# A change to a kernel

A Trainium2 kernel in Tile for eight cores. Each change is traced through the code before it is run; then its result is given, and at the end why.

## The inputs

From the reference program:

~~~python
D_MODEL = 1024
BATCH = 1
SEQ = 2048
DEPTH = 2
HEAD_DIM = 64
Q_HEADS = 8
KV_HEADS = 2
GROUP = Q_HEADS // KV_HEADS
ATTN_WIDTH = Q_HEADS * HEAD_DIM
KV_WIDTH = KV_HEADS * HEAD_DIM
WINDOW = 128
BLOCK = 128
POOL_WIDTH = D_MODEL - ATTN_WIDTH
POOL_WINDOWS = (2, 4, 8, 16)
POOL_GROUPS = len(POOL_WINDOWS)
POOL_GC = POOL_WIDTH // POOL_GROUPS
EVEN_IN = ATTN_WIDTH + 2 * KV_WIDTH + ATTN_WIDTH + POOL_WIDTH + POOL_WIDTH
EVEN_MIX = ATTN_WIDTH + POOL_WIDTH
CONV_WIDTH = D_MODEL
CONV_K = 31
ODD_IN = 3 * CONV_WIDTH
EPS = 1e-6
NEG = -1e30
N_EVEN = (DEPTH + 1) // 2
N_ODD = DEPTH // 2
kernel_name = "hybrid_swa_pool_conformer_sandwich"
_drawn_inputs = setup_float32
def setup_float32(seed: int = 0) -> dict:
    key = jax.random.key(0)
    ks = jax.random.split(key, 16)
    f32 = jnp.float32
    nrm = lambda k, shape, s: jax.random.normal(k, shape, f32) * s
    return {
        'x': nrm(ks[0], (BATCH, SEQ, D_MODEL), 1.0),
        'pre_norm': 1.0 + nrm(ks[1], (DEPTH, D_MODEL), 0.05),
        'post_norm': 1.0 + nrm(ks[2], (DEPTH, D_MODEL), 0.05),
        'a_w_in': nrm(ks[3], (N_EVEN, D_MODEL, EVEN_IN), D_MODEL ** -0.5),
        'a_sinks': nrm(ks[4], (N_EVEN, Q_HEADS), 0.5),
        'b_pool_w': nrm(ks[5], (N_EVEN, POOL_GROUPS, POOL_GC, POOL_GC), POOL_GC ** -0.5),
        'b_pool_scale': 1.0 + nrm(ks[6], (N_EVEN, POOL_WIDTH), 0.1),
        'ab_w_out': nrm(ks[7], (N_EVEN, EVEN_MIX, D_MODEL), EVEN_MIX ** -0.5),
        'c_w_in': nrm(ks[8], (N_ODD, D_MODEL, ODD_IN), D_MODEL ** -0.5),
        'c_dw_w': nrm(ks[9], (N_ODD, CONV_K, 1, CONV_WIDTH), CONV_K ** -0.5),
        'c_dw_b': nrm(ks[10], (N_ODD, CONV_WIDTH), 0.02),
        'c_ln_g': 1.0 + nrm(ks[11], (N_ODD, CONV_WIDTH), 0.05),
        'c_ln_b': nrm(ks[12], (N_ODD, CONV_WIDTH), 0.02),
        'c_w_out': nrm(ks[13], (N_ODD, CONV_WIDTH, D_MODEL), CONV_WIDTH ** -0.5),
    }
def setup_float32(seed=0):
    import zlib
    import numpy as np
    out = dict(_drawn_inputs(seed))
    spreads = {}
    factors = {'a_sinks': 4.598, 'c_ln_b': 4.863}
    for name, (base, spread) in spreads.items():
        noise = np.random.default_rng([zlib.crc32(name.encode()), seed]).standard_normal(out[name].shape)
        drawn = base * np.exp(spread * noise) if base else spread * noise
        out[name] = __import__('jax').numpy.asarray(drawn.astype(out[name].dtype))
    for name, factor in factors.items():
        out[name] = (out[name] * factor).astype(out[name].dtype)
    return out
def setup_inputs():
    return {k: jnp.asarray(v).astype(jnp.bfloat16) for k, v in setup_float32(0).items()}
~~~

## The kernel

This version passes the check below. Lines that stand in the diff are not repeated here, as marked.

~~~python
import numpy as np
import ml_dtypes
import concourse.bass as bass
import concourse.tile as tile
from concourse import mybir
BF = mybir.dt.bfloat16
F32 = mybir.dt.float32
AF = mybir.ActivationFunctionType
ALU = mybir.AluOpType
AX = mybir.AxisListType
D = 1024
EPS = 1e-6
NEG = -1e30
GROUPS = [list(range(8))]
def input_shard_spec():
    return {}
def _tables():
    bf = ml_dtypes.bfloat16
    ident = np.eye(128, dtype=np.float32)
    q = np.arange(128)[:, None]
    j = np.arange(128)[None, :]
    prev = (j > q)
    dist = np.where(prev, 128 + q - j, q - j).astype(np.float32)
# ... lines 24 to 33 stand in the diff
        percore[c, :, 0] = 1.0 if c > 0 else 0.0
        percore[c, :, 1] = 0.0 if c > 0 else 1.0
        for g, w in enumerate((2, 4, 8, 16)):
# ... lines 37 to 48 stand in the diff
    id_d = nc.inline_tensor(id_np, "k_idf")
# ... lines 50 to 55 stand in the diff
        ps = es.enter_context(tc.psum_pool(name="ps", bufs=8))
        wk = es.enter_context(tc.sbuf_pool(name="wk", bufs=2))
        dp = es.enter_context(tc.tile_pool(name="dp", bufs=1, space=bass.MemoryType.DRAM))
        s0 = ExitStack()
# ... lines 60 to 111 stand in the diff
        V.memset(onesf[:], 1.0)
        nhalf = wp.tile([128, 4], F32, name="nhalf")
        G.memset(nhalf[:], -0.5)
        def rstd_of(ss, n, name):
            r = wk.tile([128, 4], F32, name="rs_" + name, tag="rs" + name)
# ... lines 117 to 157 stand in the diff
        def wcols(w, lo):
            return lambda k: w[:, k, lo:lo + 128]
        def proj_heads(ps_ap, lo, g):
            for k in range(8):
                for b in range(2):
# ... lines 163 to 338 stand in the diff
                    T.matmul(cp[32 * gq:32 * gq + 32, :], cW[:, ct * 4 + gq, i, :], G4[:, ct * 4 + gq, i:i + 256],
# ... lines 340 to 345 stand in the diff
                for ct in range(8):
                    T.matmul(st[:, 2 * t + n:2 * t + n + 1], src[:, ct, t * 128:(t + 1) * 128], ones[:],
                             start=(ct == 0), stop=(ct == 7))
        stv = st[:].rearrange("p (t n) -> p n t", n=2)
        mu = wp.tile([128, 2], F32, name="mu")
        V.tensor_scalar(mu[:], stv[:, 0], 1.0 / D, None, ALU.mult)
        mu2 = wp.tile([128, 2], F32, name="mu2")
        V.tensor_tensor(mu2[:], mu[:], mu[:], ALU.mult)
        var = wp.tile([128, 2], F32, name="var")
        V.scalar_tensor_tensor(var[:], stv[:, 1], 1.0 / D, mu2[:], ALU.mult, ALU.subtract)
        rl = wp.tile([128, 2], F32, name="rl")
        G.tensor_scalar(rl[:], var[:], 0.0, EPS, ALU.max, ALU.add)
# ... lines 358 to 383 stand in the diff
            cc.wait_inc(cc.sems[0], inc, acquire=[ev])
        for rk in range(8):
            nc.sync.dma_start(out=out[0, rk * 256:(rk + 1) * 256, :].rearrange("(t p) d -> p t d", p=128),
                              in_=ev[:, rk, :].rearrange("p (t d) -> p t d", t=2))
~~~

## The check

Each version is built for the chip and then run in the instruction-level simulator with its race detector on. The run must end, and the outputs must be finite and agree with the reference within bounds. A version can fail by a data race, a semaphore race, a deadlock, NaN or inf, wrong values, a read of memory that it has not written, or a refusal by the build. The simulator fills memory that was never written with NaN and refuses most reads of bytes that still belong to an earlier tile. Tile gives a tile its slot at its first write; tiles of one tag take their slots in the order in which the code first writes them, while other ready work may be reordered; a deadlock over slots is found when the kernel is built.

## Change 1, to the kernel above

~~~diff
--- before.py
+++ after.py
@@ -24,10 +24,9 @@
     slopes = 2.0 ** (-8.0 * np.arange(1, 9) / 8)
     bias = np.stack([-s * dist for s in slopes], axis=1).reshape(128, 1024)
     lt = (q <= j).astype(np.float32)
-    ut = (q > j).astype(np.float32)
     m32 = np.tile(np.eye(32, dtype=np.float32), (4, 1))
-    cb = np.concatenate([ident, bias, np.tile(lt, (1, 4)), np.tile(ut, (1, 4)),
-                         prev.astype(np.float32) * NEG, m32], axis=1)
+    ca = np.concatenate([ident, m32], axis=1)
+    cb = np.concatenate([bias, np.tile(lt, (1, 4)), prev.astype(np.float32) * NEG], axis=1)
     pm = np.tile(prev, (1, 4)).astype(np.int16)
     percore = np.zeros((8, 128, 66), np.float32)
     for c in range(8):
@@ -37,12 +36,13 @@
             for t in range(16):
                 cnt = min(w, t + 1) if c == 0 else w
                 percore[c, :, 2 + g * 16 + t] = w / cnt
-    return cb.astype(bf), pm, percore, ident
+    return ca.astype(bf), cb.astype(bf), pm, percore, ident
 def kernel(tc, ins, outs):
     nc = tc.nc
     V, S, G, T = nc.vector, nc.scalar, nc.gpsimd, nc.tensor
     out = outs[0]
-    cb_np, pm_np, pc_np, id_np = _tables()
+    ca_np, cb_np, pm_np, pc_np, id_np = _tables()
+    ca_d = nc.inline_tensor(ca_np, "k_ca")
     cb_d = nc.inline_tensor(cb_np, "k_cb")
     pm_d = nc.inline_tensor(pm_np, "k_pm")
     pc_d = nc.inline_tensor(pc_np, "k_pc")
@@ -50,6 +50,7 @@
     NCB = cb_np.shape[1]
     x = ins["x"]
     pid = nc.partition_id()
+    pidg = G.partition_id()
     from contextlib import ExitStack
     with ExitStack() as es:
         wp = es.enter_context(tc.sbuf_pool(name="wp", bufs=1))
@@ -60,52 +61,57 @@
         l0 = s0.enter_context(tc.sbuf_pool(name="l0", bufs=1))
         def bank(shape, dt=F32):
             return ps.tile(shape, dt, name="bank", tag="bank")
-        xs = l0.tile([128, 3, D], BF, name="xs")
-        nc.sync.dma_start(out=xs[:, 1:3, :], in_=x[0, bass.ds(pid * 256, 256), :].rearrange("(t p) d -> p t d", p=128))
+        wA = l0.tile([128, 8, 2304], BF, name="wA")
+        wO = l0.tile([128, 8, D], BF, name="wO")
+        xs = wp.tile([128, 3, D], BF, name="xs")
+        ca = wp.tile([128, ca_np.shape[1]], BF, name="ca")
+        nc.scalar.dma_start(out=ca[:], in_=ca_d[:, :])
+        ident, m32 = ca[:, 0:128], ca[:, 128:160]
+        rowsA = l0.tile([16, 128], BF, name="rowsA")
+        nc.scalar.dma_start(out=rowsA[:], in_=ins["pre_norm"].rearrange("l (n p) -> (l n) p", p=128))
+        for t in (2, 1):
+            nc.sync.dma_start(out=xs[:, t, :], in_=x[0, bass.ds(pid * 256 + (t - 1) * 128, 128), :])
         nc.sync.dma_start(out=xs[:, 0, :], in_=x[0, bass.ds(((pid + 7) % 8) * 256 + 128, 128), :])
-        cb = wp.tile([128, NCB], BF, name="cb")
+        pc = wp.tile([128, 66], F32, name="pc")
+        nc.scalar.dma_start(out=pc[:], in_=pc_d[bass.ds(pid, 1), :, :].rearrange("o p f -> p (o f)"))
+        dww = wp.tile([31, D], BF, name="dww")
+        nc.scalar.dma_start(out=dww[:], in_=ins["c_dw_w"][0, :, 0, :])
+        cb = l0.tile([128, NCB], BF, name="cb")
         nc.scalar.dma_start(out=cb[:], in_=cb_d[:, :])
-        o = 0
-        ident = cb[:, o:o + 128]; o += 128
-        bias = cb[:, o:o + 1024]; o += 1024
-        ltm = cb[:, o:o + 512]; o += 512
-        utm = cb[:, o:o + 512]; o += 512
-        negp = cb[:, o:o + 128]; o += 128
-        m32 = cb[:, o:o + 32]; o += 32
+        bias = cb[:, 0:1024].rearrange("p (h j) -> p h j", h=8)
+        ltm = cb[:, 1024:1536]
+        negp = cb[:, 1536:1664]
         pmk = l0.tile([128, 512], mybir.dt.int16, name="pmk")
         nc.scalar.dma_start(out=pmk[:], in_=pm_d[:, :])
-        pc = wp.tile([128, 66], F32, name="pc")
-        nc.scalar.dma_start(out=pc[:], in_=pc_d[bass.ds(pid, 1), :, :].rearrange("o p f -> p (o f)"))
-        idf = wp.tile([128, 128], F32, name="idf")
-        nc.scalar.dma_start(out=idf[:], in_=id_d[:, :])
-        rows = l0.tile([44, 128], BF, name="rows")
-        r0 = 0
-        for src, n in ((ins["pre_norm"][0, :], 8), (ins["pre_norm"][1, :], 8), (ins["b_pool_scale"][0, :], 4),
-                       (ins["c_dw_b"][0, :], 8), (ins["c_ln_g"][0, :], 8), (ins["c_ln_b"][0, :], 8)):
-            nc.scalar.dma_start(out=rows[r0:r0 + n, :], in_=src.rearrange("(n p) -> n p", p=128))
-            r0 += n
-        dww = wp.tile([31, D], BF, name="dww")
-        nc.scalar.dma_start(out=dww[:], in_=ins["c_dw_w"][0, :, 0, :])
         sink = wp.tile([128, 8], BF, name="sink")
         nc.scalar.dma_start(out=sink[:], in_=ins["a_sinks"][0:1, :].partition_broadcast(128))
-        pgs = wp.tile([128, 2, D], BF, name="pgs")
-        wA = l0.tile([128, 8, 2304], BF, name="wA")
+        rowsB = l0.tile([28, 128], BF, name="rowsB")
+        r0 = 0
+        for src, n in ((ins["b_pool_scale"][0, :], 4), (ins["c_dw_b"][0, :], 8),
+                       (ins["c_ln_g"][0, :], 8), (ins["c_ln_b"][0, :], 8)):
+            nc.scalar.dma_start(out=rowsB[r0:r0 + n, :], in_=src.rearrange("(n p) -> n p", p=128))
+            r0 += n
         aw = ins["a_w_in"][0].rearrange("(k p) n -> p k n", p=128)
         for lo, hi in ((512, 768), (0, 512), (1280, 1792), (768, 1280), (1792, 2304)):
             nc.sync.dma_start(out=wA[:, :, lo:hi], in_=aw[:, :, lo:hi])
         pw = l0.tile([128, 4, 128], BF, name="pw")
         nc.sync.dma_start(out=pw[:], in_=ins["b_pool_w"][0].rearrange("g c d -> c g d"))
-        wO = l0.tile([128, 8, D], BF, name="wO")
         ow = ins["ab_w_out"][0]
         nc.sync.dma_start(out=wO[0:64, 0:4, :], in_=ow[0:256, :].rearrange("(k p) n -> p k n", p=64))
         nc.sync.dma_start(out=wO[64:128, 0:4, :], in_=ow[256:512, :].rearrange("(k p) n -> p k n", p=64))
         nc.sync.dma_start(out=wO[:, 4:8, :], in_=ow[512:1024, :].rearrange("(k p) n -> p k n", p=128))
+        pgs = wp.tile([128, 2, D], BF, name="pgs")
         for l in range(2):
             nc.sync.dma_start(out=pgs[:, l, :], in_=ins["post_norm"][l:l + 1, :].partition_broadcast(128))
-        wC = wp.tile([128, 8, 3072], BF, name="wC")
+        wab = wp.tile([128, 8, 2048], BF, name="wab")
+        wg = wp.tile([128, 8, 1024], BF, name="wg")
         cw = ins["c_w_in"][0].rearrange("(k p) n -> p k n", p=128)
-        for lo in (1024, 0, 1536, 512, 2048, 2560):
-            nc.sync.dma_start(out=wC[:, :, lo:lo + 512], in_=cw[:, :, lo:lo + 512])
+        for lo in (1024, 0, 1536, 512):
+            nc.sync.dma_start(out=wab[:, :, lo:lo + 512], in_=cw[:, :, lo:lo + 512])
+        nc.sync.dma_start(out=wg[:], in_=cw[:, :, 2048:3072])
+        idf = wp.tile([128, 128], F32, name="idf")
+        nc.sync.dma_start(out=idf[:], in_=id_d[:, :])
+        junk = wp.tile([128, D], BF, name="junk")
         ones = wp.tile([128, 1], BF, name="ones")
         V.memset(ones[:], 1.0)
         onesf = wp.tile([128, 128], F32, name="onesf")
@@ -117,41 +123,28 @@
             G.tensor_scalar(r[:, 0:n], ss, 1.0 / D, EPS, ALU.mult, ALU.add)
             G.tensor_tensor(r[:, 0:n], r[:, 0:n], nhalf[:, 0:n], ALU.pow)
             return r
-        vps = bank([128, 44], BF)
-        T.transpose(vps[:], rows[:], ident[0:44, 0:44])
-        vec = wp.tile([128, 44], F32, name="vec")
-        V.tensor_copy(vec[:], vps[:])
-        g0, g1, psc, dwb, lng, lnb = vec[:, 0:8], vec[:, 8:16], vec[:, 16:20], vec[:, 20:28], vec[:, 28:36], vec[:, 36:44]
-        sinkf = wp.tile([128, 8], F32, name="sinkf")
-        V.tensor_copy(sinkf[:], sink[:])
-        bias0 = l0.tile([128, 8, 128], BF, name="bias0")
-        V.scalar_tensor_tensor(bias0[:], negp.unsqueeze(1).broadcast_to([128, 8, 128]), pc[:, 1:2],
-                               bias.rearrange("p (h j) -> p h j", h=8), ALU.mult, ALU.add)
+        ms = es.enter_context(tc.manual_schedule(engines={mybir.EngineType.PE, mybir.EngineType.Activation,
+                                                          mybir.EngineType.DVE}))
+        vpa = bank([128, 16], BF)
+        T.transpose(vpa[:], rowsA[:], ident[0:16, 0:16])
+        pre = wp.tile([128, 16], F32, name="pre")
+        V.tensor_copy(pre[:], vpa[:])
+        g0, g1 = pre[:, 0:8], pre[:, 8:16]
+        def to_features(xn, gvec, dst, c0):
+            tp = bank([128, 8, 128], BF)
+            for k in range(8):
+                T.transpose(tp[:, k, :], xn[:, k * 128:(k + 1) * 128], ident)
+            V.tensor_tensor(dst[:, 0:5, c0:c0 + 128], tp[:, 0:5], gvec[:, 0:5].unsqueeze(2).broadcast_to([128, 5, 128]), ALU.mult)
+            for k in range(5, 8):
+                S.activation(dst[:, k, c0:c0 + 128], tp[:, k], AF.Copy, scale=gvec[:, k:k + 1])
         hT = l0.tile([128, 8, 384], BF, name="hT")
         ss0 = wp.tile([128, 3], F32, name="ss0")
-        for t in (1, 2, 0):
-            junk = wk.tile([128, D], BF, name="junk", tag="junk")
+        for t in (2, 1, 0):
             S.activation(junk[:], xs[:, t, :], AF.Square, accum_out=ss0[:, t:t + 1])
             r = rstd_of(ss0[:, t:t + 1], 1, "a")
             xn = wk.tile([128, D], BF, name="xn", tag="xn")
             V.tensor_scalar(xn[:], xs[:, t, :], r[:, 0:1], None, ALU.mult)
-            tp = bank([128, 8, 128], BF)
-            for k in range(8):
-                T.transpose(tp[:, k, :], xn[:, k * 128:(k + 1) * 128], ident)
-            V.tensor_tensor(hT[:, :, t * 128:(t + 1) * 128], tp[:], g0.unsqueeze(2).broadcast_to([128, 8, 128]), ALU.mult)
-        wtp = bank([128, 8, 32], BF)
-        for ct in range(8):
-            T.transpose(wtp[:, ct, 0:31], dww[:, ct * 128:(ct + 1) * 128], ident[0:31, 0:31])
-        wT = wp.tile([128, 8, 32], BF, name="wT")
-        V.memset(wT[:], 0.0)
-        V.tensor_scalar(wT[:, :, 0:31], wtp[:, :, 0:31], 0.5, None, ALU.mult)
-        wvp = bank([128, 4, 8, 8])
-        for gq in range(4):
-            for j in range(4):
-                T.matmul(wvp[32 * j:32 * j + 32, gq], ident[:, 32 * gq:32 * gq + 32], wT[:, :, 8 * j:8 * j + 8],
-                         start=True, stop=True)
-        wv = wp.tile([128, 8, 4, 8], BF, name="wv")
-        V.tensor_copy(wv[:], wvp[:].rearrange("p g c i -> p c g i"))
+            to_features(xn, g0, hT, t * 128)
         def proj(ps_ap, w, rhs, c0, n):
             for k in range(8):
                 T.matmul(ps_ap, w(k), rhs[:, k, c0:c0 + n], start=(k == 0), stop=(k == 7))
@@ -163,176 +156,290 @@
                     c = lo + 256 * b + 64 * g
                     T.matmul(ps_ap[64 * b:64 * b + 64], wA[:, k, c:c + 64], hT[:, k, 128:384],
                              start=(k == 0), stop=(k == 7))
+        vs = l0.tile([128, 3, 128], BF, name="vs")
+        vp = bank([128, 3, 128])
+        def vproj(t):
+            for k in range(8):
+                T.matmul(vp[:, t], hT[:, k, t * 128:(t + 1) * 128], wA[:, k, 640:768], start=(k == 0), stop=(k == 7))
+        vproj(2)
+        vproj(1)
+        qT = l0.tile([128, 4, 256], BF, name="qT")
         kT = l0.tile([128, 384], BF, name="kT")
         kp = bank([128, 384])
         proj(kp[:], wcols(wA, 512), hT, 0, 384)
         S.copy(kT[:], kp[:])
-        vs = l0.tile([128, 3, 128], BF, name="vs")
-        vp = bank([128, 3, 128])
-        for t in (1, 2, 0):
-            for k in range(8):
-                T.matmul(vp[:, t], hT[:, k, t * 128:(t + 1) * 128], wA[:, k, 640:768], start=(k == 0), stop=(k == 7))
-        V.tensor_copy(vs[:], vp[:])
-        qT = l0.tile([128, 4, 256], BF, name="qT")
-        for g in range(4):
-            qp = bank([128, 256])
-            proj_heads(qp[:], 0, g)
-            S.mul(qT[:, g], qp[:], 0.125)
+        vproj(0)
+        V.tensor_scalar(vs[:, 0], vp[:, 0], pc[:, 0:1], None, ALU.mult)
+        V.tensor_copy(vs[:, 1:3], vp[:, 1:3])
+        vd = l0.tile([128, 2, 128], BF, name="vd")
+        G.tensor_tensor(vd[:], vs[:, 1:3], vs[:, 0:2], ALU.subtract)
+        for gp in range(2):
+            qp = bank([128, 2, 256])
+            for e in range(2):
+                proj_heads(qp[:, e], 0, 2 * gp + e)
+            if gp == 0:
+                S.mul(qT[:, 0:2], qp[:], 0.125)
+            else:
+                V.tensor_scalar(qT[:, 2:4], qp[:], 0.125, None, ALU.mult)
+        vpb = bank([128, 28], BF)
+        T.transpose(vpb[:], rowsB[:], ident[0:28, 0:28])
+        vec = wp.tile([128, 28], F32, name="vec")
+        V.tensor_copy(vec[:], vpb[:])
+        psc, dwb, lng, lnb = vec[:, 0:4], vec[:, 4:12], vec[:, 12:20], vec[:, 20:28]
+        psh = wp.tile([128, 4], F32, name="psh")
+        V.tensor_scalar(psh[:], psc, 0.5, None, ALU.mult)
+        nsink = wp.tile([128, 8], F32, name="nsink")
+        V.tensor_scalar(nsink[:], sink[:], -1.0, None, ALU.mult)
+        bias0 = l0.tile([128, 8, 128], BF, name="bias0")
+        V.scalar_tensor_tensor(bias0[:], negp.unsqueeze(1).broadcast_to([128, 8, 128]), pc[:, 1:2],
+                               bias, ALU.mult, ALU.add)
+        def score_mm(qb):
+            bk = [[bank([128, 4, 128]), bank([128, 4, 128])] for kv in range(2)]
+            for g in range(4):
+                for n in range(2):
+                    for kv in range(2):
+                        r = slice(64 * kv, 64 * kv + 64)
+                        c0 = 128 + qb * 128 - 128 * n
+                        T.matmul(bk[kv][n][:, g], qT[r, g, qb * 128:qb * 128 + 128], kT[r, c0:c0 + 128], start=True, stop=True)
+            return bk
+        Ps = [l0.tile([128, 8, 128], BF, name="P%d" % i) for i in range(2)]
+        def sm_pv(bk, kv):
+            pv = wk.tile([128, 4, 128], F32, name="pv", tag="ptmp1")
+            S.copy(pv[:], bk[kv][1][:])
+            return pv
+        def sm_max(qb, kv, bk, pv):
+            h = slice(4 * kv, 4 * kv + 4)
+            cur = bk[kv][0]
+            mrg = wk.tile([128, 4, 128], F32, name="mrg", tag="ptmp0")
+            V.copy_predicated(cur[:], pmk[:].rearrange("p (g j) -> p g j", g=4), pv[:])
+            V.tensor_tensor(mrg[:], cur[:], bias0[:, h] if qb == 0 else bias[:, h], ALU.add)
+            nm = wk.tile([128, 4], F32, name="nm", tag="nm")
+            V.tensor_reduce(nm[:], mrg[:], AX.X, ALU.max)
+            V.scalar_tensor_tensor(nm[:], nm[:], -1.0, nsink[:, h], ALU.mult, ALU.min)
+            es_ = wk.tile([128, 4], F32, name="es", tag="es")
+            V.tensor_tensor(es_[:], nm[:], nsink[:, h], ALU.subtract)
+            return mrg, nm, es_
+        def sm_exp(qb, kv, st_):
+            mrg, nm, es_ = st_
+            sm = wk.tile([128, 4], F32, name="sm", tag="sm")
+            for g in range(4):
+                S.activation(Ps[qb][:, 4 * kv + g], mrg[:, g], AF.Exp, bias=nm[:, g:g + 1], accum_out=sm[:, g:g + 1])
+            S.activation(es_[:], es_[:], AF.Exp)
+            return sm
+        def sm_norm(qb, kv, st_, sm):
+            es_ = st_[2]
+            P = Ps[qb][:, 4 * kv:4 * kv + 4]
+            V.tensor_tensor(sm[:], sm[:], es_[:], ALU.add)
+            V.reciprocal(sm[:], sm[:])
+            for g in range(4):
+                V.tensor_scalar(P[:, g], P[:, g], sm[:, g:g + 1], 0.5, ALU.mult, ALU.mult)
         us = l0.tile([128, 4, 272], F32, name="us")
         sga = l0.tile([128, 4, 256], BF, name="sga")
         sgb = l0.tile([128, 4, 256], BF, name="sgb")
-        Pt = []
-        def attn_scores(qb):
-            mrg = wk.tile([128, 8, 128], F32, name="mrg", tag="mrg")
-            rmx = wk.tile([128, 8], F32, name="rmx", tag="rmx")
-            for kv in range(2):
-                r = slice(64 * kv, 64 * kv + 64)
-                cur, prv = bank([128, 4, 128]), bank([128, 4, 128])
-                for g in range(4):
-                    lq = qT[r, g, qb * 128:qb * 128 + 128]
-                    T.matmul(cur[:, g], lq, kT[r, 128 + qb * 128:256 + qb * 128], start=True, stop=True)
-                    T.matmul(prv[:, g], lq, kT[r, qb * 128:128 + qb * 128], start=True, stop=True)
-                pv = wk.tile([128, 4, 128], F32, name="pv", tag="pv")
-                S.copy(pv[:], prv[:])
-                V.copy_predicated(cur[:], pmk[:].rearrange("p (g j) -> p g j", g=4), pv[:])
-                bt = bias0[:, 4 * kv:4 * kv + 4] if qb == 0 else bias.rearrange("p (h j) -> p h j", h=8)[:, 4 * kv:4 * kv + 4]
-                V.tensor_tensor(mrg[:, 4 * kv:4 * kv + 4], cur[:], bt, ALU.add)
-                V.tensor_reduce(rmx[:, 4 * kv:4 * kv + 4], mrg[:, 4 * kv:4 * kv + 4], AX.X, ALU.max)
-            nm = wk.tile([128, 8], F32, name="nm", tag="nm")
-            V.tensor_tensor(nm[:], rmx[:], sinkf[:], ALU.max)
-            V.tensor_scalar(nm[:], nm[:], -1.0, None, ALU.mult)
-            es_ = wk.tile([128, 8], F32, name="es", tag="es")
-            V.tensor_tensor(es_[:], sinkf[:], nm[:], ALU.add)
-            S.activation(es_[:], es_[:], AF.Exp)
-            sm = wk.tile([128, 8], F32, name="sm", tag="sm")
-            P = wk.tile([128, 8, 128], BF, name="P", tag="P")
-            for h in range(8):
-                S.activation(P[:, h], mrg[:, h], AF.Exp, bias=nm[:, h:h + 1], accum_out=sm[:, h:h + 1])
-            V.tensor_tensor(sm[:], sm[:], es_[:], ALU.add)
-            V.reciprocal(sm[:], sm[:])
-            for h in range(8):
-                V.tensor_scalar(P[:, h], P[:, h], sm[:, h:h + 1], None, ALU.mult)
-            return P
         mixT = l0.tile([128, 8, 256], BF, name="mixT")
-        def attn_out(qb, P):
-            ya = bank([128, 4, 128])
-            for kv in range(2):
-                tp = bank([128, 4, 128], BF)
-                for g in range(4):
-                    T.transpose(tp[:, g], P[:, 4 * kv + g], ident)
-                pc_ = wk.tile([128, 512], BF, name="ptc", tag="ptc")
-                pp_ = wk.tile([128, 512], BF, name="ptp", tag="ptp")
-                pa_ = wk.tile([128, 512], BF, name="pta", tag="pta")
-                S.copy(pa_[:], tp[:].rearrange("p g j -> p (g j)"))
-                V.tensor_tensor(pc_[:], pa_[:], ltm, ALU.mult)
-                V.tensor_tensor(pp_[:], pa_[:], utm, ALU.mult)
-                yr = ya[64 * kv:64 * kv + 64].rearrange("p g j -> p (g j)")
-                T.matmul(yr, vs[:, qb + 1, 64 * kv:64 * kv + 64], pc_[:], start=True, stop=False)
-                T.matmul(yr, vs[:, qb, 64 * kv:64 * kv + 64], pp_[:], start=False, stop=True)
-            V.tensor_tensor(mixT[:, 0:4, qb * 128:(qb + 1) * 128], ya[:], sga[:, :, qb * 128:(qb + 1) * 128], ALU.mult)
-        for g in range(4):
+        pooled = l0.tile([128, 4, 256], BF, name="pooled")
+        def u_mm(g):
             up = bank([128, 272])
             proj(up[:], wcols(wA, 1280 + 128 * g), hT, 112, 272)
-            S.copy(us[:, g], up[:])
-        V.tensor_scalar(us[:, :, 0:16], us[:, :, 0:16], pc[:, 0:1], None, ALU.mult)
-        for g in range(4):
-            gp = bank([128, 256])
-            proj_heads(gp[:], 768, g)
-            S.activation(sga[:, g], gp[:], AF.Silu)
-        for g in range(4):
-            gp = bank([128, 256])
-            proj(gp[:], wcols(wA, 1792 + 128 * g), hT, 128, 256)
-            S.activation(sgb[:, g], gp[:], AF.Silu)
-        P0 = attn_scores(0)
-        P1 = attn_scores(1)
-        pooled = l0.tile([128, 4, 256], BF, name="pooled")
-        for g in range(4):
+            return up
+        def pool_sum(g):
+            G.tensor_scalar(us[:, g, 0:16], us[:, g, 0:16], pc[:, 0:1], None, ALU.mult)
             cur, w = us[:, g], 1
             for step in range(g + 1):
                 nx = wk.tile([128, 272], F32, name="pl", tag="pl%d" % (step % 2))
                 lo = 2 * w - 1
                 G.tensor_tensor(nx[:, lo:272], cur[:, lo:272], cur[:, lo - w:272 - w], ALU.add)
                 cur, w = nx, 2 * w
-            V.tensor_tensor(cur[:, 16:32], cur[:, 16:32], pc[:, 2 + 16 * g:18 + 16 * g], ALU.mult)
+            G.tensor_tensor(cur[:, 16:32], cur[:, 16:32], pc[:, 2 + 16 * g:18 + 16 * g], ALU.mult)
             V.scalar_tensor_tensor(pooled[:, g], cur[:, 16:272], 1.0 / w, us[:, g, 16:272], ALU.mult, ALU.subtract)
+        def gate_pair(lo, i, heads):
+            gp = bank([128, 2, 256])
+            for e in range(2):
+                if heads:
+                    proj_heads(gp[:, e], lo, 2 * i + e)
+                else:
+                    proj(gp[:, e], wcols(wA, lo + 128 * (2 * i + e)), hT, 128, 256)
+            return gp
+        def gate_ev(gp, dst, i):
+            th = wk.tile([128, 2, 256], BF, name="tg", tag="tg")
+            S.activation(th[:], gp[:], AF.Tanh, scale=0.5)
+            V.scalar_tensor_tensor(dst[:, 2 * i:2 * i + 2], th[:], 1.0, gp[:], ALU.add, ALU.mult)
+        cW = wp.tile([128, 32, 8, 32], BF, name="cW")
+        wT = l0.tile([128, 8, 32], BF, name="wT")
+        wv = l0.tile([128, 8, 4, 8], BF, name="wv")
+        def build_cw(ct):
+            G.tensor_tensor(cW[:, ct * 4:ct * 4 + 4].rearrange("p g i c -> p (g i) c"),
+                            m32.unsqueeze(1).broadcast_to([128, 32, 32]),
+                            wv[:, ct].rearrange("p g i -> p (g i)").unsqueeze(2).broadcast_to([128, 32, 32]), ALU.mult)
+        wtp = bank([128, 8, 32], BF)
+        for ct in range(8):
+            T.transpose(wtp[:, ct, 0:31], dww[:, ct * 128:(ct + 1) * 128], ident[0:31, 0:31])
+        V.memset(wT[:], 0.0)
+        V.tensor_scalar(wT[:, :, 0:31], wtp[:, :, 0:31], 0.5, None, ALU.mult)
+        wvp = bank([128, 4, 8, 8])
+        for gq in range(4):
+            for j in range(4):
+                T.matmul(wvp[32 * j:32 * j + 32, gq], ident[:, 32 * gq:32 * gq + 32], wT[:, :, 8 * j:8 * j + 8],
+                         start=True, stop=True)
+        V.tensor_copy(wv[:], wvp[:].rearrange("p g c i -> p c g i"))
+        build_cw(0)
+        build_cw(1)
+        b1 = score_mm(1)
+        pv = [sm_pv(b1, 0), sm_pv(b1, 1)]
+        up = [u_mm(0), u_mm(1)]
+        s10 = sm_max(1, 0, b1, pv[0])
+        S.copy(us[:, 0], up[0][:])
+        S.copy(us[:, 1], up[1][:])
+        e10 = sm_exp(1, 0, s10)
+        s11 = sm_max(1, 1, b1, pv[1])
+        pool_sum(0)
+        pool_sum(1)
+        b0 = score_mm(0)
+        p00 = sm_pv(b0, 0)
+        e11 = sm_exp(1, 1, s11)
+        up = [u_mm(2), u_mm(3)]
+        sm_norm(1, 0, s10, e10)
+        s00 = sm_max(0, 0, b0, p00)
+        p01 = sm_pv(b0, 1)
+        S.copy(us[:, 2], up[0][:])
+        S.copy(us[:, 3], up[1][:])
+        pool_sum(2)
+        pool_sum(3)
+        e00 = sm_exp(0, 0, s00)
+        sm_norm(1, 1, s11, e11)
+        s01 = sm_max(0, 1, b0, p01)
+        ga0 = gate_pair(768, 0, True)
+        e01 = sm_exp(0, 1, s01)
+        sm_norm(0, 0, s00, e00)
+        ga1 = gate_pair(768, 1, True)
+        gate_ev(ga0, sga, 0)
+        def att_tr(qb, kv):
+            tp = bank([128, 4, 128], BF)
+            for g in range(4):
+                T.transpose(tp[:, g], Ps[qb][:, 4 * kv + g], ident)
+            pa_ = wk.tile([128, 512], BF, name="pta", tag="pta")
+            S.copy(pa_[:], tp[:].rearrange("p g j -> p (g j)"))
+            pc_ = wk.tile([128, 512], BF, name="ptc", tag="ptc")
+            V.tensor_tensor(pc_[:], pa_[:], ltm, ALU.mult)
+            return pa_, pc_
+        def att_pv(qb, pts):
+            ya = bank([128, 4, 128])
+            for n, w in ((0, vs[:, qb]), (1, vd[:, qb])):
+                for kv in range(2):
+                    yr = ya[64 * kv:64 * kv + 64].rearrange("p g j -> p (g j)")
+                    T.matmul(yr, w[:, 64 * kv:64 * kv + 64], pts[kv][n][:], start=(n == 0), stop=(n == 1))
+            V.tensor_tensor(mixT[:, 0:4, qb * 128:(qb + 1) * 128], ya[:], sga[:, :, qb * 128:(qb + 1) * 128], ALU.mult)
+        t1 = [att_tr(1, 0), att_tr(1, 1)]
+        gate_ev(ga1, sga, 1)
+        gb0 = gate_pair(1792, 0, False)
+        sm_norm(0, 1, s01, e01)
+        att_pv(1, t1)
+        gb1 = gate_pair(1792, 1, False)
+        gate_ev(gb0, sgb, 0)
+        t0 = [att_tr(0, 0), att_tr(0, 1)]
+        gate_ev(gb1, sgb, 1)
+        for g in range(4):
             yp = bank([128, 256])
             T.matmul(yp[:], pw[:, g], pooled[:, g], start=True, stop=True)
-            V.scalar_tensor_tensor(mixT[:, 4 + g], yp[:], psc[:, g:g + 1], sgb[:, g], ALU.mult, ALU.mult)
-        attn_out(0, P0)
-        attn_out(1, P1)
-        def post(l, t, lhs, w, resid, dst):
+            V.scalar_tensor_tensor(mixT[:, 4 + g], yp[:], psh[:, g:g + 1], sgb[:, g], ALU.mult, ALU.mult)
+        for ct in range(2, 8):
+            build_cw(ct)
+        def out_mm(lhs, t, w):
             yp = [bank([128, 512]), bank([128, 512])]
             for n in range(2):
                 for k in range(8):
                     T.matmul(yp[n][:], lhs[:, k, t * 128:(t + 1) * 128], w[:, k, n * 512:(n + 1) * 512],
                              start=(k == 0), stop=(k == 7))
+            return yp
+        def post(l, yp, resid, dst):
             sq = wk.tile([128, 2], F32, name="sq", tag="sq")
+            tmp = [None, None]
             for n in range(2):
-                junk = wk.tile([128, 512], BF, name="junk2", tag="junk2")
-                S.activation(junk[:], yp[n][:], AF.Square, accum_out=sq[:, n:n + 1])
+                S.activation(junk[:, 0:512], yp[n][:], AF.Square, accum_out=sq[:, n:n + 1])
+                tmp[n] = wk.tile([128, 512], F32, name="ptmp", tag="ptmp%d" % n)
+                V.tensor_tensor(tmp[n][:], yp[n][:], pgs[:, l, n * 512:(n + 1) * 512], ALU.mult)
             G.tensor_tensor(sq[:, 0:1], sq[:, 0:1], sq[:, 1:2], ALU.add)
             r = rstd_of(sq[:, 0:1], 1, "p")
+            yield
             for n in range(2):
-                tmp = wk.tile([128, 512], F32, name="ptmp", tag="ptmp")
-                V.scalar_tensor_tensor(tmp[:], yp[n][:], r[:, 0:1], pgs[:, l, n * 512:(n + 1) * 512], ALU.mult, ALU.mult)
-                V.tensor_tensor(dst[:, n * 512:(n + 1) * 512], tmp[:], resid[:, n * 512:(n + 1) * 512], ALU.add)
+                V.scalar_tensor_tensor(dst[:, n * 512:(n + 1) * 512], tmp[n][:], r[:, 0:1],
+                                       resid[:, n * 512:(n + 1) * 512], ALU.mult, ALU.add)
         x1 = wp.tile([128, 2, D], F32, name="x1")
         h1T = wp.tile([128, 8, 256], BF, name="h1T")
-        ss1 = wp.tile([128, 2], F32, name="ss1")
-        for t in range(2):
-            post(0, t, mixT, wO, xs[:, t + 1], x1[:, t])
-            junk = wk.tile([128, D], BF, name="junk", tag="junk")
-            S.activation(junk[:], x1[:, t], AF.Square, accum_out=ss1[:, t:t + 1])
-            r = rstd_of(ss1[:, t:t + 1], 1, "b")
+        ss1 = wp.tile([128, 4], F32, name="ss1")
+        def boundary(t, yp):
+            yield from post(0, yp, xs[:, t + 1], x1[:, t])
+            for n in range(2):
+                S.activation(junk[:, 0:512], x1[:, t, n * 512:(n + 1) * 512], AF.Square,
+                             accum_out=ss1[:, 2 * t + n:2 * t + n + 1])
+            G.tensor_tensor(ss1[:, 2 * t:2 * t + 1], ss1[:, 2 * t:2 * t + 1], ss1[:, 2 * t + 1:2 * t + 2], ALU.add)
+            r = rstd_of(ss1[:, 2 * t:2 * t + 1], 1, "b")
+            yield
             xn = wk.tile([128, D], BF, name="xn", tag="xn")
-            V.tensor_scalar(xn[:], x1[:, t], r[:, 0:1], None, ALU.mult)
-            tp = bank([128, 8, 128], BF)
-            for k in range(8):
-                T.transpose(tp[:, k, :], xn[:, k * 128:(k + 1) * 128], ident)
-            V.tensor_tensor(h1T[:, :, t * 128:(t + 1) * 128], tp[:], g1.unsqueeze(2).broadcast_to([128, 8, 128]), ALU.mult)
+            V.tensor_scalar(xn[:, 0:512], x1[:, t, 0:512], r[:, 0:1], None, ALU.mult)
+            S.activation(xn[:, 512:1024], x1[:, t, 512:1024], AF.Copy, scale=r[:, 0:1])
+            yield
+            to_features(xn, g1, h1T, t * 128)
+        dum = wp.tile([128, 1], F32, name="dum")
+        S.activation(dum[:], onesf[:, 0:1], AF.Silu)
+        bB = boundary(1, out_mm(mixT, 1, wO))
+        next(bB)
+        att_pv(0, t0)
+        next(bB)
+        bA = boundary(0, out_mm(mixT, 0, wO))
+        next(bB)
+        for _ in bB:
+            pass
         s0.close()
         l1 = es.enter_context(tc.sbuf_pool(name="l1", bufs=1, reuse_waits="tile"))
         wD = l1.tile([128, 8, D], BF, name="wD")
         nc.sync.dma_start(out=wD[:], in_=ins["c_w_out"][0].rearrange("(k p) n -> p k n", p=128))
-        cW = l1.tile([128, 32, 8, 32], BF, name="cW")
-        for ct in range(8):
-            G.tensor_tensor(cW[:, ct * 4:ct * 4 + 4].rearrange("p g i c -> p (g i) c"),
-                            m32.unsqueeze(1).broadcast_to([128, 32, 32]),
-                            wv[:, ct].rearrange("p g i -> p (g i)").unsqueeze(2).broadcast_to([128, 32, 32]), ALU.mult)
         glu = l1.tile([128, 8, 296], BF, name="glu")
-        V.memset(glu[:, :, 288:296], 0.0)
-        for ct in range(8):
-            bp, ap = bank([128, 256]), bank([128, 256])
-            proj(bp[:], wcols(wC, 1024 + 128 * ct), h1T, 0, 256)
-            proj(ap[:], wcols(wC, 128 * ct), h1T, 0, 256)
-            th = wk.tile([128, 256], F32, name="th", tag="th")
-            S.activation(th[:], bp[:], AF.Tanh, scale=0.5)
-            V.scalar_tensor_tensor(glu[:, ct, 32:288], th[:], 1.0, ap[:], ALU.add, ALU.mult)
+        G.memset(glu[:, :, 288:296], 0.0)
+        def ab(ct, c0, n):
+            bk = bank([128, 2, n])
+            proj(bk[:, 0], wcols(wab, 1024 + 128 * ct), h1T, c0, n)
+            proj(bk[:, 1], wcols(wab, 128 * ct), h1T, c0, n)
+            th = wk.tile([128, n], BF, name="th", tag="th")
+            S.activation(th[:], bk[:, 0], AF.Tanh, scale=0.5)
+            V.scalar_tensor_tensor(glu[:, ct, 32 + c0:32 + c0 + n], th[:], 1.0, bk[:, 1], ALU.add, ALU.mult)
+        next(bA)
+        ab(0, 128, 128)
+        next(bA)
+        ab(1, 128, 128)
+        ab(2, 128, 128)
+        next(bA)
+        for ct in range(3, 8):
+            ab(ct, 128, 128)
+        for _ in bA:
+            pass
         snd = l1.tile([128, 8, 32], BF, name="snd")
-        V.tensor_copy(snd[:], glu[:, :, 256:288])
+        G.tensor_copy(snd[:], glu[:, :, 256:288])
         rcv = l1.tile([128, 8, 8, 32], BF, name="rcv")
         with tc.collective(replica_groups=GROUPS, shared_outs=[rcv[:]], sems=1) as cc:
             inc = cc.remote_dma_broadcast_einops(rcv[:].rearrange("p r c s -> p r (c s)"), snd[:].rearrange("p c s -> p (c s)"),
                                                  remote_sem=cc.sems[0], repeat="R p f -> S p R f")
             cc.wait_inc(cc.sems[0], inc, acquire=[rcv[:]])
-        pidv = V.partition_id()
-        V.tensor_scalar(glu[:, :, 0:32], rcv[:, bass.ds((pidv + 7) % 8, 1)].rearrange("p o c s -> p (o c) s"), pc[:, 0:1], None, ALU.mult)
+        G.tensor_scalar(glu[:, :, 0:32], rcv[:, bass.ds((pidg + 7) % 8, 1)].rearrange("p o c s -> p (o c) s"), pc[:, 0:1], None, ALU.mult)
         gd = dp.tile([D, 296], BF, name="gd")
         G4 = l1.tile([128, 32, 264], BF, name="G4")
-        gdr = gd[:].rearrange("(t g c) s -> c t g s", t=8, g=4)
-        for ct in range(8):
-            nc.sync.dma_start(out=gd[ct * 128:(ct + 1) * 128, :], in_=glu[:, ct, :])
+        gdr = gd[:].rearrange("(t g c) s -> c t g s", t=4, g=8)
+        for cp in range(4):
+            ab(2 * cp, 0, 128)
+            ab(2 * cp + 1, 0, 128)
+            nc.sync.dma_start(out=gd[cp * 256:(cp + 1) * 256, :].rearrange("(t p) s -> p t s", p=128),
+                              in_=glu[:, 2 * cp:2 * cp + 2, :])
             for j in range(4):
-                nc.sync.dma_start(out=G4[32 * j:32 * j + 32, ct * 4:ct * 4 + 4, 0:263],
-                                  in_=gdr[:, ct, :, 8 * j + 2:8 * j + 265])
+                nc.sync.dma_start(out=G4[32 * j:32 * j + 32, cp * 8:cp * 8 + 8, 0:263],
+                                  in_=gdr[:, cp, :, 8 * j + 2:8 * j + 265])
         sg = l1.tile([128, 8, 256], BF, name="sg")
-        for ct in range(8):
+        def gate(ct):
             gp = bank([128, 256])
-            proj(gp[:], wcols(wC, 2048 + 128 * ct), h1T, 0, 256)
+            proj(gp[:], wcols(wg, 128 * ct), h1T, 0, 256)
             S.activation(sg[:, ct], gp[:], AF.Silu)
         cf = l1.tile([128, 8, 256], BF, name="cf")
         csq = l1.tile([128, 8, 256], BF, name="csq")
-        for ct in range(8):
+        def conv(ct):
             cp = bank([128, 256])
             for i in range(8):
                 for gq in range(4):
@@ -340,6 +447,11 @@
                              start=(i == 0), stop=(i == 7))
             V.tensor_scalar(cf[:, ct], cp[:], dwb[:, ct:ct + 1], None, ALU.add)
             S.activation(csq[:, ct], cp[:], AF.Square, bias=dwb[:, ct:ct + 1])
+        for ct in range(3):
+            gate(ct)
+        for ct in range(8):
+            conv(ct)
+        gate(3)
         st = bank([128, 4])
         for t in range(2):
             for n, src in enumerate((cf, csq)):
@@ -358,26 +470,35 @@
         G.tensor_tensor(rl[:], rl[:], nhalf[:, 0:2], ALU.pow)
         nmr = wp.tile([128, 2], F32, name="nmr")
         V.scalar_tensor_tensor(nmr[:], mu[:], -1.0, rl[:], ALU.mult, ALU.mult)
-        RB = l1.tile([128, 2, 256], F32, name="RB")
+        gate(4)
+        gate(5)
+        RB = l1.tile([128, 2, 256], BF, name="RB")
         rbp = bank([128, 2, 256])
-        for t in range(2):
+        for t in (1, 0):
             for n, src in enumerate((rl, nmr)):
                 dg = wk.tile([128, 128], F32, name="dg", tag="dg")
                 V.tensor_scalar(dg[:], idf[:], src[:, t:t + 1], None, ALU.mult)
                 T.matmul(rbp[:, n, t * 128:(t + 1) * 128], onesf[:], dg[:], start=True, stop=True)
         S.copy(RB[:], rbp[:])
+        gate(6)
+        gate(7)
         yT = l1.tile([128, 8, 256], BF, name="yT")
-        for ct in range(8):
-            t1 = wk.tile([128, 256], F32, name="t1", tag="t1")
-            V.tensor_tensor(t1[:], cf[:, ct], RB[:, 0], ALU.mult)
-            V.tensor_tensor(t1[:], t1[:], RB[:, 1], ALU.add)
-            t2 = wk.tile([128, 256], BF, name="t2", tag="t2")
-            S.activation(t2[:], t1[:], AF.Silu, bias=lnb[:, ct:ct + 1], scale=lng[:, ct:ct + 1])
-            V.tensor_tensor(yT[:, ct], t2[:], sg[:, ct], ALU.mult)
+        for t in (1, 0):
+            c = slice(128 * t, 128 * t + 128)
+            for hf in range(2):
+                q4 = slice(4 * hf, 4 * hf + 4)
+                z = wk.tile([128, 4, 128], BF, name="z", tag="z")
+                V.tensor_tensor(z[:], cf[:, q4, c], RB[:, 0:1, c].broadcast_to([128, 4, 128]), ALU.mult)
+                V.tensor_tensor(z[:], z[:], RB[:, 1:2, c].broadcast_to([128, 4, 128]), ALU.add)
+                for e in range(4):
+                    ct = 4 * hf + e
+                    S.activation(z[:, e], z[:, e], AF.Silu, bias=lnb[:, ct:ct + 1], scale=lng[:, ct:ct + 1])
+                V.tensor_tensor(yT[:, q4, c], z[:], sg[:, q4, c], ALU.mult)
         ob = l1.tile([128, 2, D], BF, name="ob")
-        for t in range(2):
-            post(1, t, yT, wD, x1[:, t], ob[:, t])
-        ev = wC[:].rearrange("p k n -> p (k n)")[:, 0:16384].rearrange("p (r f) -> p r f", r=8)
+        for t in (1, 0):
+            for _ in post(1, out_mm(yT, t, wD), x1[:, t], ob[:, t]):
+                pass
+        ev = wab[:].rearrange("p k n -> p (k n)").rearrange("p (r f) -> p r f", r=8)
         with tc.collective(replica_groups=GROUPS, shared_outs=[ev], sems=1) as cc:
             inc = cc.remote_dma_broadcast_einops(ev, ob[:].rearrange("p t d -> p (t d)"), remote_sem=cc.sems[0],
                                                  repeat="R p f -> S p R f")
~~~

### Trace

1. Hunks in order.
 - Tables: `cb` splits into `ca` (ident, m32; 160 columns) and `cb` (bias, lt, NEG; 1664); `ut` goes.
 - Loads: `pidg`; `xs` moves to `wp`; `rows` becomes `rowsA` (16) and `rowsB` (28); `wC` becomes `wab` and `wg`; one shared `junk`.
 - `manual_schedule` fixes the order of PE, Activation and DVE.
 - Attention: `vd` replaces the upper mask, `nsink` replaces `sinkf`, Tanh gates replace Silu, and `ptmp0`/`ptmp1` also serve `mrg`/`pv`.
 - Output boundary: generators `post` and `boundary`; `cW` moves to `wp` and is built early.
 - Second layer: `ab` by token half, halo scaling on GpSimd, `gd`/`G4` in 4 chunks, reordered gates, bf16 `RB`, `z` tiles, `ev` over `wab`.

2. Constants. `ca[:, 128:160]` is m32. In `cb`, bias ends at 1024, lt at 1536, NEG at 1664, matching the slices. `rowsA` transposes to 16 columns: `g0` = 0:8, `g1` = 8:16. `rowsB` has 4+8+8+8 = 28 rows, matching `psc, dwb, lng, lnb`. Every name is loaded before its first read.

3. Does SBUF still fit? Bytes per partition, small tiles rounded to 32.
 - `wp`: xs 6144, ca 320, pc 288, dww 2048, sink 32, pgs 4096, wab 32768, wg 16384, idf 512, junk 2048, ones 32, onesf 512, nhalf 32, pre 64, ss0 32, vec 128, psh 32, nsink 32, cW 16384, x1 8192, h1T 4096, ss1 32, dum 32, five statistics 160: 94400.
 - `l0`: wA 36864, wO 16384, rowsA/rowsB 512, cb 3328, pmk 1024, pw 1024, hT 6144, vs 768, qT 2048, kT 768, vd 512, bias0 2048, Ps 4096, us 4352, sga/sgb 4096, mixT 4096, pooled 2048, wT/wv 1024: 91136.
 - `wk`, one buffer: rs 96, xn 2048, ptmp0/1 4096, nm/es/sm 96, pl0/1 2176, tg/pta/ptc 3072, sq 32, th 256, dg 512, z 1024: 13408; two make 26816.
 The total is 212352. The Trainium skill's SBUF page gives 224 KiB less 16 KiB of descriptor scratch, about 208 KiB. It fits with a few hundred bytes spare; `l1` is about 64 KiB and replaces `l0`.

4. Can fixed order deadlock the eight banks? PE first writes: vpa, three tp, vp, kp, two qp, vpb, wtp, wvp, then b1 (4), up (2), b0 (4), up (2), ga0, ga1. At b0, b1 plus up hold 6, so b0's last two banks need two releases: `sm_pv(b1, 0)` and `sm_pv(b1, 1)` lead the Activation order and need only b1. The next `up` needs two more: `sm_max` on DVE or the `us` copies, neither needing later PE work. At gb0, b0's readers `p00`, `p01`, `s00`, `s01` all stand earlier. Later, out_mm(1), ya, out_mm(0) and tp make 6. No circle over banks.

5. Can the two-slot `wk` tags lock?
 - ptmp1: pv(1,0), pv(1,1), p00, p01. p00 needs `copy_predicated` of `sm_max(1, 0)`; p01 that of `sm_max(1, 1)`; both lie earlier on DVE.
 - ptmp0/nm: s00 needs e10's reads, s01 needs e11's; both are issued earlier on Activation.
 - es: s00 follows `sm_norm(1, 0, ...)`, s01 follows `sm_norm(1, 1, ...)` in the DVE order.
 - sm: e00 needs `sm_norm(1,0)`, e01 needs `sm_norm(1,1)`; neither waits on that exp.
 - pta/ptc: t0 reuses slots read by `att_pv(1, t1)`, which PE issues before t0's transposes.
 Each release lies before its request.

6. Generators: three yields each. bB gets three `next` calls and a drain, so h1T columns 128:256 precede `ab(0, 128, 128)`. bA gets three around `ab` calls and is drained before `ab(..., 0, 128)`. After `s0.close()` bA uses only yp, xs, x1, pgs, g1, ident and wk; its out_mm read mixT and wO beforehand. All `build_cw` calls are issued before the close too.

7. Attention algebra: y = P·v_prev + (P∘lt)·(v_cur − v_prev). `vd[:, qb]` is vs[qb+1] − vs[qb], and the loop pairs `vs[:, qb]` with pa_ and `vd` with pc_. On core 0 vs[0] becomes zero and bias0 masks its keys. nm = min(−max, −sink); es = nm + sink. The Tanh gate is twice silu; 0.5 in `sm_norm` and in `psh` cancels it. vd rounds only at bf16 scale.

8. PSUM. Could `start=True` on `gp[:, 1]` or `bk[:, 1]` destroy the first half? The PSUM page says it clears bits, not data, and the first group is finished. `proj_heads` and `att_pv` interleave only partition halves, hence different quadrants. Score matmuls of the two row tiles use separate banks `bk[kv][n]`. DVE and Activation both read `tp` in `to_features` and `yp` in `post`, a collision by the PSUM page if simultaneous. Tile serializes any two engines on one bank within a tensor, so it closes. No DVE instruction has two PSUM inputs, and GpSimd receives only SBUF operands (us, vs, cW, snd, rcv among them).

9. Convolution: gd rows `cp*256` hold two ct; with t=4, g=8, c is 32, so G4 index cp*8+g is channel/32, as before. Trips cp=0 and 3 fill groups 0..7 and 24..31. Columns 0:263 are written; i=7 reads 7:263. In glu, 0:32 comes from the halo, 32:160 and 160:288 from `ab`, 288:296 from memset: all are written before the DMA.

10. Tail: `RB[:, 0:1, c]` broadcasts over four ct; both halves of yT are written. bf16 `RB` adds rounding comparable to that of cf. `wab` has 8·2048 = 16384 elements, exactly the size of `ev`; its matmul readers are tracked, with the same collective form over the old wC. `wg` matches columns 2048:3072.

11. No fault is established. The tightest place is space, a few hundred bytes spare in step 3. The riskiest new access is the shared-bank read in `to_features`, closed by Tile's bank tracking. Residual doubt lies in build checks and in collectives under the manual order. The forecast is a pass.

Verdict before the run: it passes the check (chance of passing: 77 in 100).

### Result

The version passed the check.

## Why change 1 passed

A near version deadlocked:

~~~text
concourse.bass_interp.DeadlockException: Deadlock detected!
Core 0, ins I-851, BassTilePoolBoundary (release boundary of pool l0) from kernel.py::393 deadlocked waiting for instruction I-891, InstTensorScalarPtr from kernel.py::365 to complete in instruction I-851
Core 0, ins I-851, BassTilePoolBoundary (release boundary of pool l0) from kernel.py::393 deadlocked waiting for instruction I-890, InstTensorScalarPtr from kernel.py::365 to complete in instruction I-851
Core 0, ins I-851, BassTilePoolBoundary (release boundary of pool l0) from kernel.py::393 deadlocked waiting for instruction I-1783, BassTileRelease from test.py::544 to start in instruction I-851
[cut]
~~~

From that version to this one:

~~~diff
--- before.py
+++ after.py
@@ -64,5 +64,5 @@
         wA = l0.tile([128, 8, 2304], BF, name="wA")
         wO = l0.tile([128, 8, D], BF, name="wO")
-        xs = l0.tile([128, 3, D], BF, name="xs")
+        xs = wp.tile([128, 3, D], BF, name="xs")
         ca = wp.tile([128, ca_np.shape[1]], BF, name="ca")
         nc.scalar.dma_start(out=ca[:], in_=ca_d[:, :])
~~~

The easiest place to break was `s0.close()`. `bA` is created before it, and `out_mm(mixT, 0, wO)` runs there. Its first `next(bA)` comes after the close, and its second issues `V.scalar_tensor_tensor(dst[:, n * 512:(n + 1) * 512], tmp[n][:], r[:, 0:1], resid...)` for n = 0 and 1, with `resid` being `xs[:, t + 1]`, t = 0. The line that keeps this right is `xs = wp.tile([128, 3, D], BF, name="xs")`.

The near version differs only in `xs = l0.tile(...)`. Its message has I-851, "release boundary of pool l0", waiting for I-891 and I-890, two `InstTensorScalarPtr` from one source line, and for `BassTileRelease` I-1783 to start. By the hunk headers, line 393 is `s0.close()` and line 365 is the `V.scalar_tensor_tensor` of `post` that reads `resid`, so the pair is those two residual reads. I-1783 is likely the release of `xs`; the message names no buffer. The boundary needs every accessor of an `l0` tile finished, but `manual_schedule` puts these two DVE reads behind the write of `glu` in `ab(0, 128, 128)`, and `glu` lies in `l1`, on the bytes of `l0`, so that write likely waits for the boundary in turn.

The deciding rule comes from the message, read with the code: a pool's release waits for all uses of its tiles, so no use may stand, in a fixed engine order, behind work on a later pool that takes its bytes. In the earlier kernel `xs` also lay in `l0`, but both `post(0, ...)` calls stood before `s0.close()`. With `xs` in `wp`, `bA` touches no `l0` tile after the close.

On a chip. No chip run of this version is shown, and a pass in the simulator leaves that open.

The trace in hindsight. Step 6 decided it: it counted three `next` calls and a drain for each generator, and listed "yp, xs, x1, pgs, g1, ident and wk" as all that `bA` uses after the close. Step 3 had placed `xs` in `wp`. Step 6 did not say that `xs` had left `l0` for this reason, and step 11 named space as the tightest place and the `to_features` bank sharing as the riskiest access. The sums recount: 94400 + 91136 + 26816 = 212352, against about 208 KiB. Step 6's "uses only" is too short a list: after the close `bA` also uses `junk`, `nhalf`, `ss1` and `h1T`. All four lie in `wp`, so its conclusion holds. The pass settles, for the build and simulator, the doubts over space, manual order and collectives. Bank sharing on silicon is not run.

To carry over. When a change moves work past the close of a pool, as with a generator resumed after `s0.close()`, list every tile that the later instructions read or write and check that none belongs to the closed pool.
